# Two-layer adaptive-norm trunk with four mLSTM and four retention heads

A Trainium2 kernel in Tile, and a series of changes to it. Each change is traced through the code, then its result is given.

For each of `DEPTH = 2` layers the kernel projects the tokens for eight heads on the tensor engine. Each operand is split into a high and a low F32R part, and `mm3` adds three products in PSUM. Generators queued by `launch` finish each projection step by step: convolution or rotary work on the vector and scalar engines, then stores of q and k rows to the DRAM tiles `qdr`, `kfr` and `kdr`. `attention` is one more queued generator; it walks `TABLE`, loads those rows into SBUF tiles such as the 12-slot tag `acc`, and writes normalised rows to `ndr` for the output projection. The scheduling layer adds the semaphores from the order in which the code traces accesses, so a load waits only for stores traced before it, and `late` pins chosen instructions to program order.

## The inputs

The reference program's inputs, by name, type and shape:

~~~text
x: float32 [1, 1024, 1024]
c: float32 [1, 1024]
positions: int32 [1, 1024]
w_ada: float32 [2, 1024, 3072]
b_ada: float32 [2, 3072]
norm_g: float32 [2, 1024]
w_in: float32 [2, 1024, 9224]
conv_w: float32 [2, 4, 2048]
conv_b: float32 [2, 2048]
b_igate: float32 [2, 4]
b_fgate: float32 [2, 4]
gn_m: float32 [2, 1024]
gn_r: float32 [2, 1024]
w_out: float32 [2, 2048, 1024]
final_g: float32 [1024]
~~~

## The kernel

This version passes the check below. Parts that the changes do not touch are left out, as marked.

~~~python
import math
from contextlib import ExitStack
import numpy as np
import concourse.bass as bass
import concourse.tile as tile
from concourse import mybir
from concourse.masks import make_identity
from concourse._compat import with_exitstack
F32 = mybir.dt.float32
F32R = mybir.dt.float32r
I32 = mybir.dt.int32
AF = mybir.ActivationFunctionType
ALU = mybir.AluOpType
PSUM = bass.MemoryType.PSUM
DRAM = bass.MemoryType.DRAM
P = 128
D = 1024
T = 1024
DEPTH = 2
HD = 256
NH = 4
KT = D // P
HALF = 512
CH = 256
NCH = T // CH
EPS = 1e-6
OFF_MQ, OFF_MK, OFF_MV, OFF_MO, OFF_MZ, OFF_I = 0, 1024, 2048, 3072, 4096, 5120
OFF_RQ, OFF_RK, OFF_RV, OFF_RZ = 5128, 6152, 7176, 8200
MAG_Q = 1.5 * 2.0 ** 17
MAG_I = 1.5 * 2.0 ** 23
BIG = 1e30
NB = 59
NACC = 12
NW = 5
NR = 12
WHOLE = (0, 3)
def place(t):
    return t % 2 if t // 2 in WHOLE else 0
def span(j):
    return CH if j in WHOLE else P
GAMMA = [1.0 - 2.0 ** (-5.0 - h) for h in range(NH)]
C_FREQ = 0
C_GS = 1
C_EPS = 9
C_KS = 17
N_CONST = 29
# ... lines 47 to 60 left out
    def top(v):
        m, e = math.frexp(v)
        return math.ldexp(round(m * 4096.0) / 4096.0, e)
# ... lines 64 to 67 left out
def tile_hybrid_trunk(ctx, tc, x, xt, c, positions, w_ada, b_ada, norm_g, w_in, w_blk, w_val, conv_w, conv_b,
                      b_igate, b_fgate, gn_m, gn_r, w_out, final_g, consts, out):
    nc = tc.nc
    V, A, G, PE, Q = nc.vector, nc.scalar, nc.gpsimd, nc.tensor, nc.sync
    x = x[0]
    out = out[0]
    cst = ctx.enter_context(tc.tile_pool(name="cst", bufs=1))
    big = ctx.enter_context(tc.tile_pool(name="big", bufs=NB))
    wrk = ctx.enter_context(tc.tile_pool(name="wrk", bufs=2))
    dpool = ctx.enter_context(tc.tile_pool(name="dram", bufs=1, space=DRAM))
    pp = ctx.enter_context(tc.tile_pool(name="pp", bufs=4, space=PSUM))
    pa = ctx.enter_context(tc.tile_pool(name="pa", bufs=4, space=PSUM))
    uid = [0]
    def nm(s):
        uid[0] += 1
        return f"{s}_{uid[0]}"
    def bt(dt=F32, n=512):
        return big.tile([P, n], dt, tag="b", name=nm("b"))
    def wt(tag, n, bufs, dt=F32):
        t = wrk.tile([P, 516 if tag == "acc" else n], dt, tag=tag, bufs=bufs, name=nm(tag))
        return t[:, 0:n] if tag == "acc" else t
    def ps_a():
        return pa.tile([P, 512], F32, tag="a", name=nm("pa"))
    def ps_x():
        return pp.tile([P, 512], F32, tag="x", bufs=2, name=nm("px"))
    def ps_z():
        return pp.tile([P, 512], F32, tag="z", bufs=2, name=nm("pz"))
    turn = [0]
    def ps_p():
        turn[0] ^= 1
        return ps_x() if turn[0] else ps_z()
    def f(ap):
        return ap.bitcast(F32)
    planned = [False]
    def late(ins):
        if planned[0]:
            tc.keep_in_program_order(ins)
        return ins
    class Later:
        def __getattr__(self, name):
            call = getattr(nc.vector, name)
            return lambda *a, **k: late(call(*a, **k))
    clock = [0]
    pending = []
    def launch(gen, delay=0, last=0):
        uid[0] += 1
        pending.append([clock[0] + delay, uid[0] + last * 1000000, gen])
# ... lines 115 to 125 left out
    def begin(gen):
        launch(gen, next(gen), 1)
    def drain():
        while pending:
            tick()
    def run_units(gen):
        for _ in gen:
            tick()
    def mm3(o, lt, rt, start, stop, more=False):
        PE.matmul(o, lt[0], rt[0], start=start, stop=False, skip_group_check=more)
        PE.matmul(o, lt[0], rt[1], start=False, stop=False, skip_group_check=more)
        PE.matmul(o, lt[1], rt[0], start=False, stop=stop, skip_group_check=more)
    ident = cst.tile([P, P], F32, tag="ident", name="ident")
    make_identity(nc, ident)
    ones = cst.tile([P, 1], F32, tag="ones", name="ones")
    V.memset(ones, 1.0)
    mhalf = cst.tile([P, 4], F32, tag="mhalf", name="mhalf")
    V.memset(mhalf, -0.5)
    rmask = cst.tile([P, 384], F32, tag="rmask", name="rmask")
    V.memset(rmask, 1.0)
    ones_r = cst.tile([P, P], F32R, tag="ones_r", name="ones_r")
# ... lines 147 to 149 left out
    kc = cst.tile([P, N_CONST], F32, tag="kc", name="kc")
    Q.dma_start(kc, consts)
    xdr = [dpool.tile([D, HALF], F32, name=f"xdr{i}") for i in range(2)]
    ndr = [[[dpool.tile([8, 32, HALF], F32, name=f"ndr{l}_{h}_{i}") for i in range(2)] for h in range(8)]
           for l in range(DEPTH)]
    gdr = [[[[dpool.tile([P, HALF], F32, name=f"gdr{l}_{h}_{m}_{i}") for i in range(2)] for m in range(2)]
            for h in range(8)] for l in range(DEPTH)]
    kdr = [[[dpool.tile([HD, HALF], F32, name=f"kdr{l}_{h}_{i}") for i in range(2)] for h in range(8)]
           for l in range(DEPTH)]
    qdr, kfr = ([[[dpool.tile([HD, HALF], F32, name=f"{n}{l}_{h}_{i}") for i in range(2)] for h in range(8)]
                 for l in range(DEPTH)] for n in ("qdr", "kfr"))
    vdr = [[[dpool.tile([2 * CH, HD], F32, name=f"vdr{l}_{h}_{j}") for j in range(NCH)] for h in range(8)]
           for l in range(DEPTH)]
    gbd = [dpool.tile([P, HALF], F32, name=f"gbd{i}") for i in range(2)]
    mdr = [dpool.tile([NH, T], F32, name=f"mdr{l}") for l in range(DEPTH)]
    ring = [cst.tile([P, 4 * 258], F32R, tag=f"ring{i}", name=f"ring{i}") for i in range(2)]
    ring3 = [r.rearrange("p (a c) -> p a c", a=4) for r in ring]
    taken = [0]
    cols = [None, None]
    gsh = [cst.tile([P, 2, KT], F32, tag=f"gsh{l}", name=f"gsh{l}") for l in range(DEPTH)]
    def load_ada_rows(l):
        rows = wt("rows", P, 2)
        Q.dma_start(rows[0:8, :], norm_g[l].rearrange("(r c) -> r c", c=P))
        Q.dma_start(rows[8:32, :], b_ada[l].rearrange("(r c) -> r c", c=P))
        return rows
    def load_head_rows(l):
# ... lines 176 to 180 left out
        bg = cst.tile([P, 1], F32, tag=f"bg{l}", name=f"bg{l}")
# ... lines 182 to 184 left out
    def ada_cols(l, rows):
        cl = cst.tile([P, P], F32, tag=f"cols{l}", name=f"cols{l}")
# ... lines 187 to 205 left out
    def gn_col(l, h, ct):
        return cols[l][0][:, 88 + 2 * h + ct:89 + 2 * h + ct]
    cact = cst.tile([P, KT], F32, tag="cact", name="cact")
    cth = cst.tile([P, KT], F32, tag="cth", name="cth")
    def load_cact(crow):
        pt = ps_a()
        PE.transpose(pt[:, 0:8], crow[0:8, :], ident[0:8, 0:8])
        A.activation(cth, pt[:, 0:8], AF.Tanh, scale=0.5)
        V.scalar_tensor_tensor(cact, cth, 1.0, pt[:, 0:8], ALU.add, ALU.mult)
        V.tensor_scalar(cact, cact, 0.5, None, ALU.mult)
    def finish_gsh(l, k, n, psh, psc):
        cl = cols[l][0]
        V.tensor_tensor(gsh[l][:, 1, k:k + n], psh, cl[:, 104 + k:104 + k + n], ALU.add)
        t1 = wt("sm1", 4, 2)[:, 0:n]
        V.scalar_tensor_tensor(t1, psc, 1.0, cl[:, 112 + k:112 + k + n], ALU.add, ALU.add)
        V.tensor_tensor(gsh[l][:, 0, k:k + n], t1, cl[:, k:k + n], ALU.mult)
# ... lines 222 to 229 left out
    def ada_group(raws, acc, kks):
        for kk in kks:
            if kk == 0:
                V.tensor_scalar(acc, raws[0], cact[:, 0:1], None, ALU.mult)
            else:
                V.scalar_tensor_tensor(acc, raws[kk], cact[:, kk:kk + 1], acc, ALU.mult, ALU.add)
    def ada_sums(l, g, acc, pt):
        for which in range(2):
            for i in range(2):
                PE.matmul(pt[:, 4 * g + 2 * which + i:4 * g + 2 * which + i + 1],
                          acc[:, which * 256 + i * P:which * 256 + (i + 1) * P], ones, start=True, stop=True)
# ... lines 241 to 290 left out
    def adaptive(l, gcol, gb):
        if l + 1 < DEPTH:
            yield from ada_columns_later(l + 1)
            yield from gate_cols(l, gcol)
        else:
            yield from gate_rows(l)
# ... lines 297 to 314 left out
    def norm_transpose(xt, k):
        pt = ps_a()
        for tt in range(4):
            PE.transpose(pt[:, tt * P:(tt + 1) * P], xt[tt][k // 4][:, (k % 4) * P:(k % 4 + 1) * P], ident)
        return pt
# ... lines 320 to 326 left out
    def w_block(l, c0, p):
        return w_blk[l, (c0 - 8 * (c0 > OFF_I)) // P, p]
    def ring_load(src):
        r = wt("R", 512, NR)
        Q.dma_start(r, src)
        return r
    def high(r, h=None):
        h = wt("wH", 512, NW, F32R) if h is None else h
        A.copy(h, r)
        return h
    def low(h, r, eng=G):
        lo = wt("R", 512, NR, F32R)
        eng.tensor_tensor(lo, r, f(h), ALU.subtract)
        return lo
    def split_w(r, eng=G, h=None):
        h = high(r, h)
        return tiles4(h, low(h, r, eng))
    def tiles4(h, r):
        return [(h[:, a * P:(a + 1) * P], r[:, a * P:(a + 1) * P]) for a in range(4)]
    def load_w(l, c0):
        res = []
        for r in [ring_load(w_block(l, c0, p)) for p in range(2)]:
            res += split_w(r)
        return res
    def half_block(pt, w, hT, half, k0, k1):
        for k in range(k0, k1):
            mm3(pt, w[k], hT[k][half], k == 0, k == KT - 1)
    def proj_units(w, hT, evac):
        for half in range(2):
            pt = ps_p()
            for k0 in (0, 4):
                half_block(pt, w, hT, half, k0, k0 + 4)
                if k0:
                    evac(half, pt)
                yield
    rdr = [[dpool.tile([P, HALF], F32, name=f"rdr{i}{j}") for i in range(2)] for j in range(2)]
    def rotary_tables():
        V = Later()
        c1, c2, c3 = two_pi_split()
        ts = [wt("acc", 512, NACC) for _ in range(3)]
        ang, turn, tmp, rnd, a1, pos = (t[:, i * CH:(i + 1) * CH] for t in ts for i in range(2))
        a2 = ang
        for n in range(4):
            i, cs = n // 2, slice((n % 2) * CH, (n % 2 + 1) * CH)
            if n == 0:
                Q.dma_start(pos.bitcast(I32), positions[0:1, 0:CH].to_broadcast([P, CH]))
                yield 2
            V.tensor_copy(ang, pos.bitcast(I32))
            if n < 3:
                Q.dma_start(pos.bitcast(I32), positions[0:1, (n + 1) * CH:(n + 2) * CH].to_broadcast([P, CH]))
            V.tensor_scalar(ang, ang, kc[:, C_FREQ:C_FREQ + 1], None, ALU.mult)
            V.tensor_copy(a1.bitcast(F32R), ang)
            V.tensor_tensor(a2, ang, a1, ALU.subtract)
            V.tensor_scalar(turn, a1, c3, None, ALU.mult)
            V.scalar_tensor_tensor(turn, a2, c3, turn, ALU.mult, ALU.add)
            V.scalar_tensor_tensor(turn, a2, c2, turn, ALU.mult, ALU.add)
            yield 1
            for src, cc in ((a1, c2), (a2, c1), (a1, c1)):
                V.tensor_scalar(tmp, src, cc, None, ALU.mult)
                V.tensor_scalar(rnd, tmp, MAG_I, -MAG_I, ALU.add, ALU.add)
# ... lines 387 to 389 left out
            parts = ((1, 0.0, tmp), (0, 0.25, a1))
            for which, sh, dst in parts:
                if sh:
                    V.tensor_scalar(turn, turn, sh, None, ALU.add)
# ... lines 394 to 396 left out
                V.tensor_scalar(dst, dst, 0.49999994, -0.49999994, ALU.min, ALU.max)
            for which, sh, dst in parts:
                Q.dma_start(rdr[which][i][:, cs], dst)
            yield 1
    def gate_raw(l):
        gr = wt("wgr", KT * 8, 1)
        Q.dma_start(gr.rearrange("p (k g) -> p k g", k=KT),
                    w_in[l, :, OFF_I:OFF_I + 8].rearrange("(k p) g -> p k g", p=P))
        return gr
    def gate_weights(gr):
# ... lines 407 to 409 left out
        for w in w3:
            late(A.activation(w[:, :, 4:32], ones.unsqueeze(1).to_broadcast([P, KT, 28]), AF.Copy, scale=0.0))
        for a, b in ((0, 4), (32, 0)):
            late(A.copy(w3[0][:, :, a:a + 4], gr3[:, :, b:b + 4]))
            late(V.tensor_tensor(w3[1][:, :, a:a + 4], gr3[:, :, b:b + 4], f(w3[0][:, :, a:a + 4]), ALU.subtract))
        return wg
    def gate_units(wg, hT, pgs):
# ... lines 417 to 422 left out
    def gate_chain(l, pgs, gt):
        V = Later()
        bg = cols[l][1]
        COL = wt("COL", 8 * 16, 1)
# ... lines 427 to 484 left out
        ME = wt("ME", 32, 1)
# ... lines 486 to 510 left out
    def gate_z(src, g, sign=1.0):
        th = wt("acc", 512, NACC)
        A.activation(th, src, AF.Tanh, scale=0.5 * sign)
        V.scalar_tensor_tensor(g, th, 1.0, src, ALU.add, ALU.mult)
    def gate_o(src, g, store, sign=1.0):
        th = wt("acc", 512, NACC)
        A.activation(th, src, AF.Tanh, scale=0.5 * sign)
        V.scalar_tensor_tensor(g, th, 1.0, g, ALU.add, ALU.mult)
        late(Q.dma_start(store, g))
    def z_evac(res, m):
        def evac(half, pz):
            res[m][half] = wt("acc", 512, NACC)
            gate_z(pz, res[m][half])
        return evac
    def o_evac(res, m, store):
        def evac(half, po):
            gate_o(po, res[m][half], store[m][half])
        return evac
    def zcol(hg, m):
        return (OFF_MZ if hg < 4 else OFF_RZ) + (hg % 4) * HD + m * P
    def ocol(hg, m):
        return OFF_MO + hg * HD + m * P
# ... lines 533 to 535 left out
        def whole(pair):
            t = wt("acc", 512, NACC)
            V.tensor_tensor(t, f(pair[0]), f(pair[1]), ALU.add)
            return t
        def keep(name, t):
            pair = (bt(F32R), bt(F32R))
            split_to(pair, t)
            F[name].append(pair)
# ... lines 544 to 559 left out
    POOL_LOW = ("S1", "S3", "a22")
    PRODUCT = {"a11": ("X", "11"), "S1": ("Z", "U1"), "S2": ("X", "U2"), "a12": ("Y", "21"), "S4": ("Z", "22"),
               "S3": ("X", "U3"), "a22": ("X", "U4")}
    VNAMES = ("a12", "a11", "S2", "S1", "S3", "a22", "S4")
# ... lines 564 to 574 left out
    class Feeder:
        def __init__(self, now, jobs, slots):
            self.events, self.forms, self.now = [], {}, now
            at = [{} for _ in jobs]
# ... lines 579 to 584 left out
        def run(self):
            while self.events and self.events[0][0] <= self.now:
                self.events.pop(0)[1]()
        def step(self):
            self.now += 1
            self.run()
        def take(self, j, n):
            return self.forms.pop((j, n))()
# ... lines 593 to 595 left out
            def ev(t, fn, *args):
                self.events.append((t, lambda: fn(*args)))
            def load(n, src):
                raw[n] = ring_load(src)
            def add(n, src):
                G.dma_start(raw[n], src, accum_op=ALU.add)
            def total(n, one, two):
                raw[n] = raw[one]
                V.tensor_tensor(raw[n], raw[one], raw[two], ALU.add)
            def hi(n):
                h[n] = high(raw[n])
            def lo(n, eng):
                r[n] = low(h[n], raw[n], eng)
# ... lines 609 to 628 left out
    def pair_forms(l, cols2):
        def add(feed, j, at):
            blk = [[w_block(l, c, kh) for kh in range(2)] for c in cols2]
            r, h = feed.quad(blk, at, 1)
            feed.forms.update({(j, n): lambda n=n: tiles4(h[n], r[n]) for n in at})
        return add
    def vpair_forms(l, heads):
        def add(feed, j, at):
            got = [feed.quad([[w_val[l, h, kh * 2 + kp] for kh in range(2)] for h in heads], at, 2)
                   for kp in range(2)]
            feed.forms.update({(j, n): lambda n=n: [(h[n][:, a * HD:(a + 1) * HD], r[n][:, a * HD:(a + 1) * HD])
                                                    for r, h in got for a in range(2)] for n in at})
        return add
    def pair_product(F, done, loose=False, conv=False):
        bank, keep, full = {}, {}, {}
        def halo(n, pt):
            if conv:
                V.tensor_copy(full[n][:, 0:3], pt[:, HALF - 3:HALF])
# ... lines 647 to 673 left out
    def vpair_product(l, F, heads):
        banks, keeps = [{}, {}], [{}, {}]
        def store(part, i, half, src):
            vH, vL = (wt("acc", 512, NACC, F32R) for _ in range(2))
            A.activation(vH, src, AF.Copy, scale=-1.0 if i else 1.0)
            yield 1
            if i:
                V.scalar_tensor_tensor(vL, src, -1.0, f(vH), ALU.mult, ALU.subtract)
            else:
                V.tensor_tensor(vL, src, f(vH), ALU.subtract)
            yield 1
            dst = vdr[l][heads[i]][half * 2 + part].rearrange("(i t p) c -> i p t c", i=2, p=P)
            for o, v in zip(dst, (vH, vL)):
                late(Q.dma_start(o, f(v).rearrange("p (t c) -> p t c", t=2)))
# ... lines 688 to 718 left out
        return product
    def z_gate(src, g, sign, store=None):
        th = wt("acc", 512, NACC)
        A.activation(th, src, AF.Tanh, scale=0.5 * sign)
        yield 1
        V.scalar_tensor_tensor(g, th, 1.0, src, ALU.add, ALU.mult)
        if store is not None:
            yield 1
            late(Q.dma_start(store, g))
    def o_gate(src, g, store, sign, wait=0):
        th = wt("acc", 512, NACC)
        A.activation(th, src, AF.Tanh, scale=0.5 * sign)
        yield 1 + wait
        V.scalar_tensor_tensor(g, th, 1.0, g, ALU.add, ALU.mult)
        yield 1
        late(Q.dma_start(store, g))
    def z_done(store):
        def done(m, half, src):
            launch(z_gate(src, wt("acc", 512, NACC), -1.0 if m else 1.0, store[m][half]))
        return done
    def zo_done(store):
        g, got = {}, {}
        def done(o, half, src):
            got[o, half] = src
            if not o:
                g[half] = wt("acc", 512, NACC)
                launch(z_gate(src, g[half], 1.0))
            if (1 - o, half) in got:
                launch(o_gate(got[1, half], g[half], store[half], -1.0, 1 - o))
        return done
    def split_to(dst, src, eng=G):
        A.copy(dst[0], src)
        eng.tensor_tensor(dst[1], src, f(dst[0]), ALU.subtract)
    def conv_chain(l, hg, which, m, half, pt):
        cl = cols[l][0]
        ct = which * 8 + hg * 2 + m
        acc = wt("acc", 512, NACC)
        o = 3 * half
        A.activation(acc, pt[:, o:o + HALF], AF.Identity, bias=cl[:, 8 + ct:9 + ct], scale=cl[:, 72 + ct:73 + ct])
        yield 1
        for d in range(1, 4):
            wcol = cl[:, 24 + 16 * (3 - d) + ct:25 + 16 * (3 - d) + ct]
            e = 0 if half else d
            V.scalar_tensor_tensor(acc[:, e:], pt[:, o + e - d:o + HALF - d], wcol, acc[:, e:], ALU.mult, ALU.add)
        yield 1
        th = wt("acc", 512, NACC)
        A.activation(th, acc, AF.Tanh, scale=0.5)
        yield 1
        V.scalar_tensor_tensor(acc, th, 1.0, acc, ALU.add, ALU.mult)
        yield 1
        yield from spill(acc, l, hg, which, m, half)
    def k_store(src, l, hg, m, half):
        zt = wt("acc", 512, NACC)
        n = HALF - half * CH
        a = n // P
        V.transpose(zt[:, 0:n].rearrange("p (b a c) -> p a b c", a=a, c=32),
                    src[:, 0:n].rearrange("p (a b c) -> p a b c", a=a, c=32))
        return lambda: late(Q.dma_start(kdr[l][hg][half][m * P:(m + 1) * P, 0:n], zt[:, 0:n]))
    def k_load(l, hg, j):
        half = j // 2
        a = 2 if half else 4
        kr = wt("acc", 512, NACC)
        src = kdr[l][hg][half].rearrange("(b i) t -> i b t", i=32)
        for tb in range(4):
            o = tb * a * 32 + (j % 2) * 64
            Q.dma_start(kr[tb * 32:(tb + 1) * 32, :].rearrange("i (b c) -> i b c", c=64), src[:, :, o:o + 64])
        return kr
    def k_split(kr, hg, j, kt, gt):
        h, ml = hg % 4, hg < 4
        k3 = kr.rearrange("p (b t c) -> p t b c", t=2, c=32)
        kH, kL = bt(F32R), bt(F32R)
        kt[j] = (kH.rearrange("p (a b) -> p a b", a=2), kL.rearrange("p (a b) -> p a b", a=2))
        for tt in range(2):
            if ml:
                s = gt["we"][:, h, 2 * j + tt:2 * j + tt + 1]
            else:
                e = C_KS + 3 * h + (tt if j in WHOLE else 2)
                s = kc[:, e:e + 1]
            dH, dL = (x[:, tt, :].rearrange("p (b c) -> p b c", c=32) for x in kt[j])
            late(A.activation(dH, k3[:, tt], AF.Copy, scale=s))
            late(V.scalar_tensor_tensor(dL, k3[:, tt], s, f(dH), ALU.mult, ALU.subtract))
    def spill(src, l, hg, which, m, half):
        dst = (kfr if which else qdr)[l][hg][half].rearrange("(a p) t -> a p t", p=P)
        store = k_store(src, l, hg, m, half) if which else None
        yield 1
        if which:
            store()
        late(Q.dma_start(dst[m], src))
    def conv_done(l, hg, which):
        late_one = []
        def one(m, half, src, delay=0):
            launch(conv_chain(l, hg, which, m, half, src), delay)
        def done(m, half, src):
            if m and half:
                late_one.append(src)
                return
            one(m, half, src)
            if m:
                one(1, 1, late_one[0], 1)
        return done
    def rot_done(l, hg, which, cosT, sinT):
        got = {}
        def chain(half):
            p0, n1 = got[0, half], got[1, half]
            for m, (one, two, op) in enumerate(((cosT, sinT, ALU.add), (sinT, cosT, ALU.subtract))):
                s, a = wt("acc", 512, NACC), wt("acc", 512, NACC)
                V.tensor_tensor(a, n1, two[half], ALU.mult)
                V.tensor_tensor(s, p0, one[half], ALU.mult)
                V.tensor_tensor(s, s, a, op)
                yield 1
                done = spill(s, l, hg, which, m, half)
                launch(done, next(done))
        def done(m, half, src):
            got[m, half] = src
            if (1 - m, half) in got:
                launch(chain(half), 1 - half)
        return done
    def load_rotary(rot):
        for which in range(2):
            for i in range(2):
                t = wt("dm", 512, 2) if which == 0 else wt("nd", 516, 1) if i == 0 else bt()
                Q.dma_start(t[:, 0:HALF], rdr[which][i])
                A.activation(t[:, 0:HALF], t[:, 0:HALF], AF.Sin, scale=2.0 * math.pi)
                rot[which].append(t[:, 0:HALF])
    busy = [False]
    TABLE = ("q0 k0 d0 t0", "", "v0", "Q0 K0 m0 d1", "s0 k1", "S0", "m1 q1 K1", "v1", "Q1", "V001 t1", "S1 k2 q2", "U01",
             "s1 d2 K2", "v2 Q2", "V10 U2 m2", "S2", "t2 d3", "V11 U3 k3", "s2 q3", "v3 K3", "Q3 m3", "V20 U4",
             "S3", "", "V21 U5", "", "", "", "V30", "V31", "")
    RELEASE = 22
    def attention(l, hg, gt):
        h, ml = hg % 4, hg < 4
        W = HD + 2 if ml else HD
        sds = [None] * NCH
        nrm = [None] * NCH
        st = {"state": None, "cf": None}
        qs, kx, kt, vs = ([None] * NCH for _ in range(4))
        raws = {}
        def load_qk(what, j):
            if j < NCH:
                raw = raws[what, j] = wt("acc", 512, NACC)
                dr = kfr if what == "k" else qdr
                Q.dma_start(raw.rearrange("p (a t) -> p a t", a=2),
                            dr[l][hg][j // 2].rearrange("(a p) t -> p a t", p=P)[:, :, (j % 2) * CH:(j % 2 + 1) * CH])
        def split_qk(what, j):
            if j < NCH:
                raw = raws.pop((what, j))
                t = wt("q", 1024, 2, F32R) if what == "q" else wt("kc", 1024, 1, F32R)
                (kx if what == "k" else qs)[j] = t
                split_to((t[:, 0:512], t[:, 512:1024]), raw)
        def load_v(j):
            if j < NCH:
                r = ring3[taken[0] % 2]
                taken[0] += 1
                Q.dma_start(f(r[:, :, 0:HD]), vdr[l][hg][j].rearrange("(a p) c -> p a c", p=P))
                vs[j] = (r[:, 0:2], r[:, 2:4])
        dms = {}
        def dm_load(j):
            if ml and j < NCH:
                dm = dms[j] = wt("dm", 512, 2)[:, 0:384]
                Q.dma_start(dm[:, 0:256], mdr[l][h:h + 1, j * CH:(j + 1) * CH].to_broadcast([P, CH]))
                if j in WHOLE:
                    Q.dma_start(dm[:, 256:384], mdr[l][h:h + 1, j * CH + P:(j + 1) * CH].to_broadcast([P, P]))
        def dm_make(j):
            if ml and j < NCH:
                dm = dms[j]
                for tt, (a, b) in enumerate(((0, 256), (256, 384)) if j in WHOLE else ((0, 128), (128, 256))):
                    late(G.affine_select(dm[:, a:b], dm[:, a:b], [[1, b - a]], ALU.is_ge, BIG, base=0, channel_multiplier=-1))
                    late(A.activation(dm[:, a:b], dm[:, a:b], AF.Exp, scale=-1.0, bias=gt["C4"][:, 2 * j + tt, 0, h:h + 1]))
        def piece(t, i, dt, a, n):
            o = i * 512 + dt * CH + a
            return t[:, o:o + n]
# ... lines 890 to 895 left out
        def scores(j):
# ... lines 897 to 924 left out
            yield 1
            s2 = sds[j] = (wt("sH", 384, 1, F32R)[:, 0:n], wt("sL", 384, 1, F32R)[:, 0:n])
            if j in WHOLE:
                hi, lo, src = s2[0], s2[1], sd[:, 0:n]
            else:
                (hi, lo), src = [x.rearrange("p (t b) -> p t b", t=2) for x in s2], s4[:, :, 0]
            A.copy(hi, src)
            G.tensor_tensor(lo, src, f(hi), ALU.subtract)
        def update(tiles):
# ... lines 934 to 940 left out
            for dt in range(2):
# ... lines 942 to 946 left out
                if first:
                    A.copy(cf[:, dt, 0:W], pu[:, 0:W])
                else:
                    dec = gt["dc"][:, h, tiles[0] - 2:tiles[0] - 1] if ml else float(np.float32(GAMMA[h] ** P))
                    V.scalar_tensor_tensor(cf[:, dt, 0:W], cf[:, dt, 0:W], dec, pu[:, 0:W], ALU.mult, ALU.add)
            st["state"] = new
            yield 1
            A.copy(new[0][:, :, 0:W], cf[:, :, 0:W])
            yield 1
            V.tensor_tensor(new[1][:, :, 0:W], cf[:, :, 0:W], f(new[0][:, :, 0:W]), ALU.subtract)
        def values(j, tts):
            state = st["state"]
            sH, sL = sds[j]
            if tts[0] == 0:
                st["nd"] = wt("nd", 516, 1).rearrange("p (a b) -> p a b", a=2) if ml else None
                nrm[j] = st["nd"][:, :, 0:HD] if ml else wt("n", 512, 1).rearrange("p (a b) -> p a b", a=2)
            nd3 = st["nd"]
            src = {}
            ahead = {}
            if j == 0:
                pairs = [(tt, si, 256 if si else tt * P) for tt in tts for si in range(tt + 1)]
                for part in range(2):
                    for tt, si, so in pairs:
                        if tt not in ahead:
                            ahead[tt] = ps_a()
                        for i in range(2 - part):
                            PE.matmul(ahead[tt][:, 0:W], (sH, sL)[part][:, so:so + P], vs[j][i][:, si, 0:W],
                                      start=part + i + si == 0, stop=part == 1 and si == tt)
            for tt in tts:
                pi = None
                if j > 0:
                    pi = ps_a()
                    for part in range(2):
                        for dt in range(2):
                            for i in range(2 - part):
                                PE.matmul(pi[:, 0:W], piece(qs[j], i, dt, tt * P, P),
                                          state[part][:, dt, 0:W], start=part + dt + i == 0,
                                          stop=ml and part + dt == 2)
                    if ml:
                        A.activation(nd3[:, tt, 0:W], pi[:, 0:W], AF.Copy,
                                     scale=gt["wi"][:, h, 2 * j + tt - 2:2 * j + tt - 1])
                acc = not ml and j > 0
                po = pi if acc else ahead[tt] if j == 0 else ps_a()
                sources = [(tt, tt * P)]
                if j in WHOLE:
                    sources = [(si, 256 if si else tt * P) for si in range(tt + 1)] if j else []
                for n, (si, so) in enumerate(sources):
                    mm3(po[:, 0:W], (sH[:, so:so + P], sL[:, so:so + P]),
                        (vs[j][0][:, si, 0:W], vs[j][1][:, si, 0:W]), n == 0 and not acc, n == len(sources) - 1)
                if ml:
                    if j > 0:
                        launch(gather(nd3[:, tt, 0:W], po[:, 0:W]), 1)
                    else:
                        A.copy(nd3[:, tt, 0:W], po[:, 0:W])
                else:
                    src[tt] = nrm[j][:, tt, :]
                    A.copy(src[tt], po[:, 0:HD])
            if not ml:
                launch(normalise(j, tts, src), 1)
            elif tts[-1] == 1:
                launch(normalise(j, (0, 1), [nd3[:, tt, 0:HD] for tt in range(2)]), 1)
        def gather(nd, po):
            V.tensor_tensor(nd, po, nd, ALU.add)
            return
            yield
        def normalise(j, tts, src):
            n, a, b = len(tts), tts[0], tts[-1] + 1
            st6 = wt("st6", 12, 2)
            mv3 = wt("mv", 4, 2).rearrange("p (a b) -> p a b", a=2)
            for tt in tts:
                V.bn_stats(st6[:, 6 * tt:6 * tt + 6], src[tt])
                V.bn_aggr(mv3[:, tt, :], st6[:, 6 * tt:6 * tt + 6])
            va = wt("va", 2, 2)[:, 0:n]
            rs = wt("rsd", 2, 2)[:, 0:n]
            if ml:
                den = st["nd"][:, :, HD]
                r = wt("qd", 2, 2)
                V.scalar_tensor_tensor(r, den, -1.0, den, ALU.mult, ALU.max)
                V.tensor_tensor(r, r, gt["em3"][:, h, 2 * j:2 * j + 2], ALU.max)
                V.scalar_tensor_tensor(va, r, EPS, r, ALU.mult, ALU.mult)
                V.tensor_tensor(va, va, mv3[:, :, 1], ALU.add)
                G.tensor_tensor(rs, va, mhalf[:, 0:2], ALU.pow)
            else:
                e = C_EPS + 2 * h + place(2 * j + a)
                V.tensor_tensor(va, mv3[:, a:b, 1], kc[:, e:e + n], ALU.add)
                G.tensor_tensor(rs, va, mhalf[:, 0:n], ALU.pow)
            yield 1
            nmu = wt("nmu", 2, 2)[:, 0:n]
            late(V.scalar_tensor_tensor(nmu, mv3[:, a:b, 0], -1.0, rs, ALU.mult, ALU.mult))
            for i, tt in enumerate(tts):
                late(A.activation(nrm[j][:, tt, :], src[tt], AF.Identity, scale=rs[:, i:i + 1], bias=nmu[:, i:i + 1]))
            if tts[-1] == 1:
                yield 1
                yield from finish(j)
        def finish(j):
            half = j // 2
            z = wt("zt", 512, 1)
            late(V.transpose(z.rearrange("p (b t c) -> p t b c", b=8, c=32), nrm[j].rearrange("p a (b c) -> p a b c", c=32)))
            yield 1
            for tb in range(4):
                src = z[tb * 32:(tb + 1) * 32, :].rearrange("p (b t) -> p b t", b=8)
                o = tb * P + (j % 2) * 64
                late(Q.dma_start(ndr[l][hg][half][:, :, o:o + 64].rearrange("b j t -> j b t"), src))
        krs = {}
        def kt_load(j):
            krs[j] = k_load(l, hg, j)
        def kt_split(j):
            k_split(krs.pop(j), hg, j, kt, gt)
        def run(what):
            op, a = what[0], [int(x) for x in what[1:]]
# ... lines 1057 to 1079 left out
        busy[0] = True
        for n, step in enumerate(TABLE):
            if n == RELEASE:
                busy[0] = False
# ... lines 1084 to 1087 left out
        def __init__(self, l):
            self.l, self.yT, self.fetched, self.ready = l, [None] * 16, [], []
            self.todo = [(half, cc, k) for half in range(2) for cc in range(2) for k in (*range(8, 16), *range(8))]
# ... lines 1091 to 1101 left out
        def make(self, n=1):
            for cc, k, raw, yr, gr in self.fetched[:n]:
                if cc == 0:
                    hg, ct = k // 2, k % 2
                    g4 = gr.rearrange("p (a b c) -> p a b c", a=4, c=32)
                    V.tensor_tensor(g4, yr.rearrange("p (b a c) -> p a b c", a=4, c=32), g4, ALU.mult)
                    y2 = (bt(F32R), bt(F32R))
                    gn = gn_col(self.l, hg, ct)
                    A.activation(y2[0], gr, AF.Copy, scale=gn)
                    V.scalar_tensor_tensor(y2[1], gr, gn, f(y2[0]), ALU.mult, ALU.subtract)
                    self.yT[k] = y2
                wH = high(raw)
                self.ready.append((self.yT[k], (wH, low(wH, raw, G if cc else V))))
            del self.fetched[:n]
        def take(self):
            self.make(2 - len(self.ready))
            self.fetch(3 - len(self.fetched))
            return self.ready.pop(0)
# ... lines 1120 to 1163 left out
    def keep_rows(half, xn):
        def keep(ct):
            z = wt("acc", 512, NACC)
            V.transpose(z.rearrange("p (b c) -> p b c", c=32), xn[ct].rearrange("p (b c) -> p b c", c=32))
            Q.dma_start(xdr[half][ct * P:(ct + 1) * P, :], z)
        return keep
    def residual_rows(half, cc, tt):
        xr = bt()
        src = xdr[half].rearrange("(g i) (b j) -> b i g j", i=32, j=32)[:, :, cc * 16:(cc + 1) * 16, :]
        for b in range(4):
            Q.dma_start(xr[b * 32:(b + 1) * 32, :].rearrange("i (g j) -> i g j", j=32), src[4 * tt + b])
        return xr
    def residual_later(half, cc, ready):
        for tt in range(4):
            yield 2
            ready.append(residual_rows(half, cc, tt))
    def row_evac(gb, xnew, ss, done=None, ready=()):
        def evac(half, cc, tt, bank):
            xr = ready[tt] if done else residual_rows(half, cc, tt)
# ... lines 1183 to 1194 left out
    def new_ss():
        return cst.tile([P, 8], F32, tag="ss", bufs=2, name=nm("ss")).rearrange("p (a b) -> p a b", a=4)
    def row_rstd(ss, tag, rows=(0, 1, 2, 3)):
        n = len(rows)
        s = cst.tile([P, 4], F32, tag=tag, bufs=2, name=nm("s"))[:, 0:n]
        V.tensor_tensor(s, ss[:, rows[0]:rows[-1] + 1, 0], ss[:, rows[0]:rows[-1] + 1, 1], ALU.add)
        rs = cst.tile([P, 4], F32, tag=tag + "r", bufs=2, name=nm("rs"))
# ... lines 1202 to 1204 left out
    def norm_later(l, xn, sq, hT, half, keep, gaps):
# ... lines 1206 to 1209 left out
        s = cst.tile([P, 4], F32, tag="nrm", bufs=2, name=nm("s"))
        rs = cst.tile([P, 4], F32, tag="nrmr", bufs=2, name=nm("rs"))
# ... lines 1212 to 1221 left out
        R = bt()
        A.copy(R, pr)
        yield gaps[2]
        for k in range(KT):
# ... lines 1226 to 1231 left out
            yield 1
    def final_scale(xn, rs, tt, half, fg):
        row = half * 4 + tt
        for cc in range(2):
# ... lines 1236 to 1242 left out
    def final_root(ss, tt):
        s, rs = (cst.tile([P, 4], F32, tag=t, bufs=2, name=nm(t))[:, 0:1] for t in ("nrm", "nrmr"))
        V.tensor_scalar(s, ss[:, tt, 0:1], ss[:, tt, 1:2], EPS * D, ALU.add, ALU.add)
        G.tensor_tensor(rs, s, mhalf[:, 0:1], ALU.pow)
        return rs
    def final_later(xn, ss, half, fg):
        for tt in range(4):
            yield 2
            final_scale(xn, final_root(ss, tt), tt, half, fg)
    def gains_later(xn, fg):
        for tt in range(4):
            yield 2
            V.tensor_tensor(xn[tt][0], xn[tt][0], fg[0], ALU.mult)
# ... lines 1256 to 1266 left out
    def w_raw(col, p):
        return ring_load(w_block(0, col, p))
# ... lines 1269 to 1290 left out
    for l in range(DEPTH):
# ... lines 1292 to 1406 left out
        F = {}
# ... lines 1408 to 1421 left out
        def job_forms(job):
# ... lines 1423 to 1425 left out
            if what in "za":
                h = arg[0]
                c = (zcol(h, 0), zcol(h, 1)) if what == "z" else (zcol(h, arg[1]), ocol(h, arg[1]))
                return pair_forms(l, c)
            h, which = arg[0], what == "k"
            c = ((OFF_RK if which else OFF_RQ) if h > 3 else (OFF_MK if which else OFF_MQ)) + h % 4 * HD
            return pair_forms(l, (c, c + P))
        slots = slot_order([what for what, _ in jobs])
        feed = Feeder(-1, [job_forms(j) for j in jobs], slots)
        launch(adaptive(l, gcol, gb), 2 if l else 30)
        def job_product(what, arg):
            h = arg[0]
# ... lines 1438 to 1441 left out
            if what == "a":
                return pair_product(F, zo_done(gdr[l][h][arg[1]]))
            which = int(what == "k")
            if h == 4 and not which:
                load_rotary(rot)
            if h > 3:
                return pair_product(F, rot_done(l, h, which, *rot), True)
            return pair_product(F, conv_done(l, h, which), conv=True)
        going, forms, left = {}, {}, {}
        loads = OutLoads(l)
        for j, n, part in slots:
            left[j] = left.get(j, 0) + 1
        for j, n, part in slots:
            if j not in going:
                going[j] = job_product(*jobs[j])
            feed.step()
            if part == 0:
                forms[j] = feed.take(j, n)
            going[j](n, part, forms[j])
            tick()
            if sum(left.values()) == 5:
                loads.fetch(2)
            elif sum(left.values()) == 3:
                loads.make()
            left[j] -= 1
            if left[j] == 0 and jobs[j][0] == "k":
                launch(attention(l, jobs[j][1][0], gt), 5, 1)
        nhT = [[None, None] for _ in range(KT)]
        if l == DEPTH - 1:
            fg = []
            for i in range(2):
                gb.append(bt())
                Q.dma_start(gb[i], gbd[i])
            for cc in range(2):
                t = bt()
                Q.dma_start(t, final_g[cc * 512:(cc + 1) * 512].unsqueeze(0).to_broadcast([P, 512]))
                V.tensor_scalar(t, t, math.sqrt(D), None, ALU.mult)
                fg.append(t)
        for half in range(2):
            if l < DEPTH - 1:
                xn, sq = [None] * KT, bt()
                keep = keep_rows(half, xn)
                evac = column_evac(gcol, xn, sq, keep)
                run_units(out_units(l, half, 0, loads, evac))
                run_units(out_units(l, half, 1, loads, evac, 2 if half else 0))
                launch(norm_later(l + 1, xn, sq, nhT, half, keep, (1, 2, 0) if half else (3, 3, 11)))
                continue
            xn = [[None, None] for _ in range(4)]
            ss = new_ss()
            run_units(out_units(l, half, 0, loads, row_evac(gb, xn, ss)))
            launch(gains_later(xn, fg))
            if half == 0:
                run_units(out_units(l, half, 1, loads, row_evac(gb, xn, ss)))
                launch(final_later(xn, ss, half, fg))
            else:
                ready = []
                launch(residual_later(1, 1, ready))
                last = row_evac(gb, xn, ss, lambda tt: final_scale(xn, roots[tt], tt, 1, fg), ready)
                run_units(out_units(l, half, 1, loads, last, 4))
        hT = nhT
_INS = ['x', 'xt', 'c', 'positions', 'w_ada', 'b_ada', 'norm_g', 'w_in', 'w_blk', 'w_val', 'conv_w', 'conv_b', 'b_igate', 'b_fgate',
        'gn_m', 'gn_r', 'w_out', 'final_g']
_OUTS = [((1, T, D), 'float32')]
def kernel(**inputs):
    import numpy as _np
    import concourse.bacc as _bacc
    from concourse.bass_utils import run_bass_kernel_spmd as _run
    nc = _bacc.Bacc("TRN2", target_bir_lowering=False, num_devices=1, dynamic_dma_scratch_size=1024)
    arrays, args = {}, []
# ... lines 1511 to 1515 left out
    for name in _INS:
        a = _np.ascontiguousarray(laid[name] if name in laid else inputs[name])
        arrays[f"in_{name}_dram"] = a
        args.append(nc.dram_tensor(f"in_{name}_dram", a.shape, mybir.dt.from_np(a.dtype), kind="ExternalInput").ap())
    a = shape_constants()
    arrays["in_consts_dram"] = a
    args.append(nc.dram_tensor("in_consts_dram", a.shape, mybir.dt.from_np(a.dtype), kind="ExternalInput").ap())
    for i, (shape, dtype) in enumerate(_OUTS):
        dt = mybir.dt.from_np(_np.dtype(dtype))
        args.append(nc.dram_tensor(f"out_{i}_dram", shape, dt, kind="ExternalOutput").ap())
# ... lines 1526 to 1531 left out
~~~

## The check

Each version is built for the chip and then run in the instruction-level simulator with its race detector on. The run must end, and the outputs must be finite and agree with the reference within bounds. A version can fail by a data race (a PSUM bank conflict among them), a semaphore race, a deadlock, NaN or inf, wrong values, a read of memory that it has not written, or a refusal by the build. The simulator fills memory that was never written with NaN and refuses most reads of bytes that still belong to an earlier tile. Tile gives a tile its slot at its first write; tiles of one tag take their slots in the order in which the code first writes them, while other ready work may be reordered; a deadlock over slots is found when the kernel is built.

## Change 1, to the kernel above

~~~diff
--- before.py
+++ after.py
@@ -766,14 +766,14 @@
         yield 1
         V.scalar_tensor_tensor(acc, th, 1.0, acc, ALU.add, ALU.mult)
         yield 1
-        yield from spill(acc, l, hg, which, m, half)
+        spill(acc, l, hg, which, m, half)
     def k_store(src, l, hg, m, half):
         zt = wt("acc", 512, NACC)
         n = HALF - half * CH
         a = n // P
         V.transpose(zt[:, 0:n].rearrange("p (b a c) -> p a b c", a=a, c=32),
                     src[:, 0:n].rearrange("p (a b c) -> p a b c", a=a, c=32))
-        return lambda: late(Q.dma_start(kdr[l][hg][half][m * P:(m + 1) * P, 0:n], zt[:, 0:n]))
+        late(Q.dma_start(kdr[l][hg][half][m * P:(m + 1) * P, 0:n], zt[:, 0:n]))
     def k_load(l, hg, j):
         half = j // 2
         a = 2 if half else 4
@@ -799,10 +799,8 @@
             late(V.scalar_tensor_tensor(dL, k3[:, tt], s, f(dH), ALU.mult, ALU.subtract))
     def spill(src, l, hg, which, m, half):
         dst = (kfr if which else qdr)[l][hg][half].rearrange("(a p) t -> a p t", p=P)
-        store = k_store(src, l, hg, m, half) if which else None
-        yield 1
         if which:
-            store()
+            k_store(src, l, hg, m, half)
         late(Q.dma_start(dst[m], src))
     def conv_done(l, hg, which):
         late_one = []
@@ -826,8 +824,7 @@
                 V.tensor_tensor(s, p0, one[half], ALU.mult)
                 V.tensor_tensor(s, s, a, op)
                 yield 1
-                done = spill(s, l, hg, which, m, half)
-                launch(done, next(done))
+                spill(s, l, hg, which, m, half)
         def done(m, half, src):
             got[m, half] = src
             if (1 - m, half) in got:
~~~

The change makes `spill` and `k_store` plain functions that issue their stores at once, and `conv_chain` and `rot_done` call `spill` directly instead of running it as a generator. Two things are to be checked: whether every store to `kdr`, `kfr` and `qdr` is traced before `attention` loads those rows, and whether the `acc` slots can still be released in order with the stores issued beside `V.transpose`.

Four `yield 1` stand in `conv_chain` between the first `A.activation` and `spill`, and the fifth, inside `spill`, is gone. In `rot_done` the stores now follow the `yield 1` of each `m` directly, where `launch(done, next(done))` held them one tick more. On both paths the `kdr` store and `late(Q.dma_start(dst[m], src))` are traced one tick sooner. Their readers, `load_qk` and `k_load`, run from `attention`, whose `launch` keeps its delay of 5 and whose `TABLE` is unaltered. Stores move forward and loads stay, so every row that the kernel above stores ahead of its load is still ahead.

`acc` has `NACC = 12` slots. The only `acc` tile that `spill` and `k_store` make is `zt`, and `V.transpose` first writes it in the same tick as it did, because the first step of the old generator already called `k_store`. The order of first writes on the tag is therefore unchanged. Only last readers move: `zt` is read by its store, `src` by the transpose and the `dst[m]` store, all now within one call. Each slot can be released sooner, and no first write comes to depend on a later release.

Verdict: it passes the check.

Result: the version passed the check.

## Change 2, on top of change 1

~~~diff
--- before.py
+++ after.py
@@ -773,7 +773,7 @@
         a = n // P
         V.transpose(zt[:, 0:n].rearrange("p (b a c) -> p a b c", a=a, c=32),
                     src[:, 0:n].rearrange("p (a b c) -> p a b c", a=a, c=32))
-        late(Q.dma_start(kdr[l][hg][half][m * P:(m + 1) * P, 0:n], zt[:, 0:n]))
+        return lambda: late(Q.dma_start(kdr[l][hg][half][m * P:(m + 1) * P, 0:n], zt[:, 0:n]))
     def k_load(l, hg, j):
         half = j // 2
         a = 2 if half else 4
@@ -1462,7 +1462,7 @@
                 loads.make()
             left[j] -= 1
             if left[j] == 0 and jobs[j][0] == "k":
-                launch(attention(l, jobs[j][1][0], gt), 5, 1)
+                launch(attention(l, jobs[j][1][0], gt), 4, 1)
         nhT = [[None, None] for _ in range(KT)]
         if l == DEPTH - 1:
             fg = []
~~~

The change makes `k_store` return a function that issues the `kdr` store, rather than issue it itself, and launches `attention` after four ticks instead of five. Two things are to be checked: whether every `kfr` and `qdr` row is stored before `load_qk` reads it under the new delay, and whether every `kdr` row that `k_load` reads has had its store issued through `spill`.

`spill` ends with `late(Q.dma_start(dst[m], src))`, which issues the `qdr` or `kfr` row in the call itself. `conv_chain` reaches that call after four `yield 1`, and `attention` now has a delay of 4; the kernel above has five against 5, its fifth inside `spill`. The stores of `rot_done` have likewise moved by one tick. Stores and loads shift together, and `last` = 1 adds 1000000 to the number `launch` gives `attention`, which sorts it behind a chain due at the same clock. `load_qk` finds its rows.

For `kdr`, the `Q.dma_start` into `kdr[l][hg][half]` now sits inside the lambda that `k_store` returns. `spill` calls it as a bare statement, `k_store(src, l, hg, m, half)`, so the lambda is dropped and never called. `V.transpose` still fills `zt`, but nothing copies `zt` to DRAM.

Both `conv_chain` and `rot_done` go through this `spill`, so the loss covers every head. When `kt_load(0)` calls `k_load`, its four `Q.dma_start` read `kdr` rows that no store has written, and the simulator supplies NaN.

Verdict: it produces NaN or inf.

Result: the version produced NaN or inf.

~~~text
NonfiniteError: kdr0_4_0_195 has 16384 nan elements, 100%
~~~

## Change 3, to the kernel above

~~~diff
--- before.py
+++ after.py
@@ -766,7 +766,7 @@
         yield 1
         V.scalar_tensor_tensor(acc, th, 1.0, acc, ALU.add, ALU.mult)
         yield 1
-        yield from spill(acc, l, hg, which, m, half)
+        spill(acc, l, hg, which, m, half)
     def k_store(src, l, hg, m, half):
         zt = wt("acc", 512, NACC)
         n = HALF - half * CH
~~~

The change has `conv_chain` end with a direct call of `spill` in place of `yield from spill`, and leaves `spill`, `k_store` and `rot_done` as they are. Two things are to be checked: whether `rot_done` still receives from `spill` an object that `next(done)` and `launch` can run, and whether the call in `conv_chain` issues the `qdr`, `kfr` and `kdr` stores that `attention` reads.

`rot_done` still runs `done = spill(s, l, hg, which, m, half)` and `launch(done, next(done))`. `spill` contains `yield 1`, so calling it makes a generator: `next(done)` performs the transpose where `which` is set and returns 1, and the queue later resumes it for the stores. The retention heads, `h > 3`, get their rows.

In `conv_chain` the last line is now `spill(acc, l, hg, which, m, half)`. With that `yield 1` in its body, the call only builds a generator object. No statement of `spill` is executed, the object is not passed to `launch`, and it is discarded. Neither `k_store` nor `late(Q.dma_start(dst[m], src))` is reached, for q or for k.

`conv_done` serves the heads with `h` up to 3. When `attention` runs for one of them, the first step of `TABLE` is `"q0 k0 d0 t0"`. `q0` comes first: `load_qk` reads columns 0 to 255 of all 256 rows of `qdr[l][hg][0]`, both values of `m`, none of them stored. The unwritten DRAM holds NaN, and it is met there before the equally empty `kfr` and `kdr`.

Verdict: it produces NaN or inf.

Result: the version produced NaN or inf.

~~~text
NonfiniteError: qdr0_0_0_219 has 65536 nan elements, 100%
~~~
